# A change to a kernel

A Trainium2 kernel in raw Bass. Each change is traced through the code before it is run; then its result is given, and at the end why.

## The inputs

From the reference program:

~~~python
D_MODEL = 2048
BATCH = 1
SEQ = 256
DEPTH = 1
DEC_BATCH = 8
DEC_SEQ = 16
PAST_LEN = 256
CHUNK = 64
SWA_WIDTH = D_MODEL // 2
GLA_WIDTH = D_MODEL - SWA_WIDTH
SWA_HEAD_DIM = 64
SWA_HEADS = SWA_WIDTH // SWA_HEAD_DIM
SWA_KV_HEADS = max(1, SWA_HEADS // 8)
SWA_GROUP = SWA_HEADS // SWA_KV_HEADS
WINDOW = 128
WINDOW_CHUNKS = WINDOW // CHUNK
BAND = (WINDOW_CHUNKS + 1) * CHUNK
GLA_HEADS = 4
GLA_DV = GLA_WIDTH // GLA_HEADS
GLA_DK = GLA_DV // 2
GLA_GATE_RANK = 16
GLA_GATE_NORM = 16.0
GLA_BLOCK = 16
N_GROUPS = 4
EXPERTS_PER_GROUP = 8
N_EXPERTS = N_GROUPS * EXPERTS_PER_GROUP
TOP_K = 2
EXPERT_HIDDEN = D_MODEL // 4
MOE_BLOCK = 128
N_MOD = 6
EPS = 1e-6
NEG_INF = -1e30
IN_SIZES = (SWA_HEADS * SWA_HEAD_DIM, SWA_KV_HEADS * SWA_HEAD_DIM, SWA_KV_HEADS * SWA_HEAD_DIM,
            GLA_HEADS * GLA_DK, GLA_HEADS * GLA_DK, GLA_HEADS * GLA_DV, GLA_HEADS * GLA_DV,
            GLA_GATE_RANK)
D_IN = sum(IN_SIZES)
~~~

The reference program's inputs, by name, type and shape:

~~~text
x_prompt: float32 [1, 256, 2048]
x_sample: float32 [8, 16, 2048]
cache_swa_k: float32 [1, 8, 128, 2, 64]
cache_swa_v: float32 [1, 8, 128, 2, 64]
state_gla: float32 [1, 8, 4, 128, 256]
c_prompt: float32 [1, 2048]
c_sample: float32 [8, 2048]
g_mix_norm: float32 [1, 2048]
g_ffn_norm: float32 [1, 2048]
w_ada: float32 [1, 2048, 12288]
b_ada: float32 [1, 12288]
w_in: float32 [1, 2048, 4368]
attn_sinks: float32 [1, 16]
w_gla_gate: float32 [1, 16, 512]
b_gla_gate: float32 [1, 512]
g_gla_norm: float32 [1, 256]
w_out: float32 [1, 2048, 2048]
w_router_group: float32 [1, 2048, 4]
b_router_group: float32 [1, 4]
w_router_expert: float32 [1, 2048, 32]
b_router_expert: float32 [1, 32]
w_expert_gate: float32 [1, 32, 2048, 512]
w_expert_up: float32 [1, 32, 2048, 512]
w_expert_down: float32 [1, 32, 512, 2048]
g_final: float32 [2048]
~~~

## The kernel

This version passes the check below. Parts that the changes do not touch are left out, as marked.

~~~python
from contextlib import ExitStack
import concourse.bass as bass
from concourse import mybir
from concourse.alu_op_type import AluOpType as ALU
ACT = mybir.ActivationFunctionType
AX = mybir.AxisListType
F32 = mybir.dt.float32
I32 = mybir.dt.int32
U32 = mybir.dt.uint32
P = 128
D = 2048
KC = D // P
NT = 3
TOK = NT * P
NMOD = 6
DEC_B, DEC_T = 8, 16
WIN, CHUNK, HD = 128, 64, 64
SWA_H, SWA_KV = 16, 2
DK, DV, GH, GB = 128, 256, 4, 16
NE, GRP, EPG = 32, 4, 8
HID = 512
W = 64
NOVER = 2 * TOK // W
QN = 512
EPS = 1e-6
BIG = 4096.0
NEG = -1e30
COL_KV, COL_QB, COL_VB, COL_AB = 1024, 1280, 2304, 4352
PRE = 8
RING = 12
U_ADA0 = 0
U_KVA = 2 * KC
U_T = U_KVA + 3
U_V = U_T + 48
U_OUT = U_V + 48
U_MOE = U_OUT + 16
UE = 12
def wait_count(eng, sem, n):
    if not isinstance(n, int) or n > 0:
        eng.wait_ge(sem, n)
def peeled(eng, body, times, chain=None, per=0):
    body(0)
    if chain:
        chain.loop_from_one(per)
    with eng.Fori(1, times) as i:
        if chain:
            chain.enter(i, per)
        body(i)
        if chain:
            chain.leave(times)
class Chain:
    def __init__(self, eng, sem):
        self.eng, self.sem, self.n, self.extra, self.at = eng, sem, 0, 0, 0
    def __call__(self, ins):
        ins.then_inc(self.sem, 1)
        self.n += 1
        self.eng.wait_ge(self.sem, self.extra + self.n)
    def count(self, ins):
        ins.then_inc(self.sem, 1)
        self.n += 1
    def wait(self):
        self.eng.wait_ge(self.sem, self.extra + self.n)
    def loop_from_one(self, per):
        self.n -= per
    def enter(self, i, per):
        self.at, self.per, self.extra = self.n, per, i * per
    def leave(self, times):
        assert self.n - self.at == self.per, (self.n - self.at, self.per)
        self.n, self.extra = self.at + times * self.per, 0
def encoder_step(nc, A, O, stop_at=99):
    with ExitStack() as ctx:
        def sb(name, shape, dt=F32):
            return ctx.enter_context(nc.sbuf_tensor(name, shape, dt))
        def sem(name):
            return ctx.enter_context(nc.semaphore(name))
        ring = sb("ring", [P, RING * D])
        xbuf = sb("xbuf", [P, NT * D])
        hbuf = sb("hbuf", [P, KC * TOK])
        zbuf = sb("zbuf", [P, 16 * TOK])
        dbuf = sb("dbuf", [P, 2 * D])
        kva = sb("kva", [P, NT, 256])
        modr = sb("modr", [P, NMOD, QN])
        low = sb("low", [P, 1024])
        abT = low[:, 0:TOK]
        wgate = low[:, 512:1024]
        gheadb = sb("gheadb", [P, DV])
# ... lines 87 to 98 left out
        rs = sb("rs", [P, 3, 4])
        rt = low[:, 0:NT * 256].rearrange("p (t c) -> p t c", t=NT)
        gtab = sb("gtab", [P, NE + 1])
        stab = sb("stab", [P, NE])
        dest_i = sb("dest_i", [P, 2 * NT], I32)
        tok_i = sb("tok_i", [P, 2 * NT], I32)
        gate = sb("gate", [P, 2, NT])
        ov_f = hbuf[0:1, 4096:5120]
        ov_i = sb("ov_i", [1, 64], I32)
        cur = sb("cur", [P, 8, 1], I32)
        gcur, scur, ocur_i = cur[:, 0:2, :], cur[:, 2:4, :], cur[:, 4, :]
        ocur = stat[:, 56:60].unsqueeze(2)
        bank = [ctx.enter_context(nc.psum_tensor(f"bank{i}", [P, QN], F32)) for i in range(8)]
        h2_dram = nc.dram_tensor("h2_rows", (2 * TOK, D // 2), F32, kind="Internal").ap()
        y_dram = nc.dram_tensor("y_rows", (4 * TOK, D // 2), F32, kind="Internal").ap()
        slots_dram = nc.dram_tensor("slot_table", (NE * TOK + P, 1), I32, kind="Internal").ap()
        def unit(s):
            return ring[:, s * D:(s + 1) * D]
# ... lines 117 to 142 left out
        PT = dbuf[:, 3072:4096].rearrange("p (u n) -> p u n", u=2)
# ... lines 144 to 149 left out
        AT = arena[:, 4096:4608]
# ... lines 151 to 156 left out
        kflat = kva[:, :, :].rearrange("p t c -> p (t c)")
        wr = kflat[:, 0:576].rearrange("p (k c) -> p k c", k=KC)
        br = kflat[:, 576:612]
        tab_a = hbuf[:, 5120:5152].bitcast(I32)
        tab_f = hbuf[:, 5152:5248].rearrange("p (q e) -> p q e", q=3)
        gbc = dbuf[:, :].rearrange("p (q c) -> p q c", q=2)
        mul_tmp = zbuf[:, 0:1536].rearrange("p (u c) -> p u c", u=NT)
        h2 = [zbuf[:, 2048:4096], zbuf[:, 4096:6144]]
        sq_tmp = zbuf[:, 2048:6144]
        x1_parts = stat[:, 8:20].rearrange("p (t b) -> p t b", t=NT)
        xg = [zbuf[:, 1024 * u:1024 * u + 1024] for u in range(2)]
        xeT = [zbuf[:, 2048 + 1024 * u:3072 + 1024 * u].rearrange("p (c q s) -> p c q s", c=8, q=2)
               for u in range(2)]
        ysb = [zbuf[:, 4096 + 1024 * u:5120 + 1024 * u] for u in range(2)]
        sg = [hbuf[:, 256 * u:256 * u + 256] for u in range(2)]
        hid = [hbuf[:, 512 + 256 * u:768 + 256 * u] for u in range(2)]
        hidT = [hbuf[:, 1024 + 256 * u:1280 + 256 * u].rearrange("p (c q s) -> p c q s", c=2, q=2)
                for u in range(2)]
        gfin = hbuf[:, 2048:4096]
        yk = [ring[:, 4096 * t:4096 * t + 4096].rearrange("p (k d) -> p k d", k=2) for t in range(NT)]
        sqf = ring[:, 12288:14336]
        loaded = [sem(f"loaded{s}") for s in range(RING)]
        unit_used = sem("unit_used")
        x_in, c_in, small_in, cache_in, bias_in = (sem(n) for n in ("x_in", "c_in", "small_in", "cache_in", "bias_in"))
        ident_ready, gate_zero, consts = sem("ident_ready"), sem("gate_zero"), sem("consts")
        c_exp, cT_ps, cT_sb = sem("c_exp"), sem("cT_ps"), sem("cT_sb")
        xsq, xn, xT_ps, xT_sb = sem("xsq"), sem("xn"), sem("xT_ps"), sem("xT_sb")
        mods, modT_ps, modT_sb = sem("mods"), sem("modT_ps"), sem("modT_sb")
        h_prompt, h_sample = sem("h_prompt"), sem("h_sample")
        ev_a, ev_v = sem("ev_a"), sem("ev_v")
        kv_out, vnew_in = sem("kv_out"), sem("vnew_in")
        kdup_sb, kT_ps, kT_sb = sem("kdup_sb"), sem("kT_ps"), sem("kT_sb")
        sc_ps, sc_sb, nm_sb, p_exp, p_sb = sem("sc_ps"), sem("sc_sb"), sem("nm_sb"), sem("p_exp"), sem("p_sb")
        pT_ps, pT_sb, o_ps, o_sb = sem("pT_ps"), sem("pT_sb"), sem("o_ps"), sem("o_sb")
        lg_ps, lg_abs, lg_ln, lg_sb = sem("lg_ps"), sem("lg_abs"), sem("lg_ln"), sem("lg_sb")
        cum_ps, cum_exp, qk_sb, a_ps, a_sb = sem("cum_ps"), sem("cum_exp"), sem("qk_sb"), sem("a_ps"), sem("a_sb")
        s_in = [sem("s_in0"), sem("s_in1")]
        s_st = [sem("s_st0"), sem("s_st1")]
        kv_ps, s_new, inter, sp_out = sem("kv_ps"), sem("s_new"), sem("inter"), sem("sp_out")
        osq, r_exp, og_sb, ogT_ps, ogT_sb = sem("osq"), sem("r_exp"), sem("og_sb"), sem("ogT_ps"), sem("ogT_sb")
        gbc_ps, gbc_sb = sem("gbc_ps"), sem("gbc_sb")
        x_in2, x1, x1sq, x1sum = sem("x_in2"), sem("x1"), sem("x1sq"), sem("x1sum")
        bc_ps, h2_v = sem("bc_ps"), sem("h2_v")
        h2_out = [sem("h2_out0"), sem("h2_out1"), sem("h2_out2")]
        h2T_ps, h2T_sb, logit_ps = sem("h2T_ps"), sem("h2T_sb"), sem("logit_ps")
        g_exp, rank_rdy, rank_ps, dest_rdy = sem("g_exp"), sem("rank_rdy"), sem("rank_ps"), sem("dest_rdy")
        slots_init, slots_set, slots_in, tabs = sem("slots_init"), sem("slots_set"), sem("slots_in"), sem("tabs")
        ov_rdy, xg_zero, gfin_in = sem("ov_rdy"), sem("xg_zero"), sem("gfin_in")
        gat = [sem("gat0"), sem("gat1")]
        sct = [sem("sct0"), sem("sct1")]
        eT_ps, eT_v, eT_a = sem("eT_ps"), sem("eT_v"), sem("eT_a")
        gu_ps, gu_exp, hid_sb, hT_ps, hT_sb = sem("gu_ps"), sem("gu_exp"), sem("hid_sb"), sem("hT_ps"), sem("hT_sb")
        y_v, y_a, moe_done, y_gated = sem("y_v"), sem("y_a"), sem("moe_done"), sem("y_gated")
        yk_in = [sem("yk_in0"), sem("yk_in1"), sem("yk_in2")]
        fin_rs, fin_mul = sem("fin_rs"), sem("fin_mul")
        fin_sum, fin_sq, fin_rdy, fin_out = sem("fin_sum"), sem("fin_sq"), sem("fin_rdy"), sem("fin_out")
        rlog, rstd = sem("rlog"), sem("rstd")
        ocur_rdy = sem("ocur_rdy")
        ocur_in, router_in = sem("ocur_in"), sem("router_in")
        ch_v, ch_a, ch_p, ch_r = sem("ch_v"), sem("ch_a"), sem("ch_p"), sem("ch_r")
        w_ada, w_in, w_out = A["w_ada"][0], A["w_in"][0], A["w_out"][0]
        ada_v = w_ada.rearrange("(k p) (m c) -> p k m c", p=P, m=NMOD)
        in_v = w_in.rearrange("(k p) c -> p k c", p=P)
        out_v = w_out.rearrange("(k p) c -> p k c", p=P)
        eg_v = A["w_expert_gate"][0].rearrange("e (k p) f -> p e k f", p=P)
        eu_v = A["w_expert_up"][0].rearrange("e (k p) f -> p e k f", p=P)
        ed_v = A["w_expert_down"][0].rearrange("e (k p) d -> p e k d", p=P)
        st_v = A["state_gla"][0].rearrange("b h k v -> b k h v")
        so_v = O["gla_state_sample"][0].rearrange("b h k v -> b k h v")
        yout = [O["y_prompt"][0, 0:P, :], O["y_prompt"][0, P:2 * P, :],
                O["y_sample"].rearrange("b t d -> (b t) d")]
        y_rows = y_dram.rearrange("(k t p g) c -> t p k (g c)", k=2, t=NT, g=2)
        h2_rows = h2_dram.rearrange("(t p g) c -> t p (g c)", t=NT, g=2)
        H2_STEPS = [(q, t, q) for q in range(4) for t in range(2)] + [(4 + q, 2, q) for q in range(4)]
        LOGIT_BANK = (2, 5, 2)
        GATE_BANKS = ((3, 4, 6, 7), (0, 1, 6, 7))
        def steps_done(n):
            return 2 * n if n <= 4 else 4 + n
        def kv_bank(i, h):
            return (2, 0)[i % 2] + h // 2
        def loads_before(s):
            return len(range(s, U_MOE, PRE)) if s < PRE else 0
        block = ctx.enter_context(nc.Block())
        @block.sync
        def _(sp):
            sp.dma_start(crow[0:1, :], A["c_prompt"]).then_inc(c_in, 16)
            sp.dma_start(crow[1:9, :], A["c_sample"]).then_inc(c_in, 16)
            for t in range(2):
                sp.dma_start(x[:, t, :], A["x_prompt"][0, t * P:(t + 1) * P, :]).then_inc(x_in, 16)
            sp.dma_start(x[:, 2, :], A["x_sample"].rearrange("b t d -> (b t) d")).then_inc(x_in, 16)
            def fetch(n, src, dst=None, shift=0):
                if n >= PRE:
                    sp.wait_ge(unit_used, n - PRE + 1 + shift)
                dst = unit(n % PRE) if dst is None else dst
                sp.dma_start(dst, src).then_inc(loaded[n % PRE], 16)
            def quad(s):
                return unit(s).rearrange("p (k c) -> p k c", k=4)
# ... lines 254 to 262 left out
            for first, col, step in ((U_T, 0, COL_QB), (U_V, COL_VB, 2 * QN)):
                with sp.Fori(0, 2) as a:
                    n = first
                    for b in range(2):
# ... lines 267 to 270 left out
                        for k in range(8 * b, 8 * b + 8):
                            fetch(n, ada_v[:, k, bass.ds(a + (2 if first == U_T else 4), 1), :]
                                  .rearrange("p m c -> p (m c)"), None, 24 * a)
                            n += 1
            with sp.Fori(0, 2) as a:
# ... lines 276 to 325 left out
        def _(pool):
# ... lines 327 to 375 left out
            g.iota(iota_e[:, :], [[1, NE]], base=0, channel_multiplier=0, allow_small_or_imprecise_dtypes=True)
            g.iota(token[:, :, :], [[TOK, 2], [P, NT]], base=0, channel_multiplier=1, allow_small_or_imprecise_dtypes=True)
            link(g.iota(tok_i[:, :], [[TOK, 2], [P, NT]], base=0, channel_multiplier=1))
            link(g.memset(half[0:64, :], 0.0))
            link(g.memset(half[64:128, :], 1.0))
# ... lines 381 to 385 left out
            for q in range(4):
                g.dma_start(bias[32 * q:32 * q + 32, :, :], bv[q:q + 1].broadcast_to([32, NMOD, QN])).then_inc(bias_in, 16)
                g.dma_start(grow[32 * q:32 * q + 32, 0:1, :], gm[q:q + 1].broadcast_to([32, 1, QN])).then_inc(bias_in, 16)
                g.dma_start(grow[32 * q:32 * q + 32, 1:2, :], gf[q:q + 1].broadcast_to([32, 1, QN])).then_inc(bias_in, 16)
            pool.wait_ge(gate_zero, 1)
            for q in range(4):
                g.dma_start(wgate[32 * q:32 * q + 16, :], A["w_gla_gate"][0]).then_inc(small_in, 16)
            g.dma_start(wgate[16:17, :], A["b_gla_gate"]).then_inc(small_in, 16)
            g.dma_start(gheadb[:, :], A["g_gla_norm"].broadcast_to([P, DV])).then_inc(small_in, 16)
            g.dma_start(sinkb[:, :], A["attn_sinks"].broadcast_to([P, SWA_H])).then_inc(small_in, 16)
            sk = A["attn_sinks"].rearrange("a (j h u) -> u h a j", j=SWA_KV, u=2)
            for u in range(2):
                for h in range(4):
                    r = 64 * u + 16 * h
                    g.dma_start(sinks_s[r:r + 16, :], sk[u, h].broadcast_to([16, SWA_KV]),
                                allow_slow_non_contiguous=True).then_inc(small_in, 16)
            ck = A["cache_swa_k"][0].rearrange("b w j c -> w b j c")
# ... lines 403 to 421 left out
            g.dma_start(wr[:, :, GRP:], A["w_router_expert"][0].rearrange("(k p) c -> p k c", p=P)).then_inc(router_in, 16)
            g.dma_start(br[:, 0:GRP], A["b_router_group"].broadcast_to([P, GRP])).then_inc(router_in, 16)
            g.dma_start(br[:, GRP:], A["b_router_expert"].broadcast_to([P, NE])).then_inc(router_in, 16)
            for b in range(DEC_B):
                u = b % 2
# ... lines 427 to 450 left out
            pool.wait_ge(slots_init, 16)
            pool.wait_ge(dest_rdy, 1)
            for c in range(2 * NT):
                g.indirect_dma_start(slots_dram, bass.IndirectOffsetOnAxis(dest_i[:, c:c + 1].bitcast(U32), 0),
                                     tok_i[:, c:c + 1], None).then_inc(slots_set, 16)
            pool.wait_ge(slots_set, 16 * 2 * NT)
            tv = slots_dram[0:NE * TOK].rearrange("(e s) a -> s (e a)", e=NE)
            for q in range(2):
                g.dma_start(tab_a[64 * q:64 * q + 64, :], tv[0:W, :], allow_slow_non_contiguous=True).then_inc(slots_in, 16)
            for t in range(NT):
                pool.wait_ge(h2_out[t], 16)
            pool.wait_ge(logit_ps, NT)
            g.dma_start(gfin, A["g_final"].unsqueeze(0).broadcast_to([P, D])).then_inc(gfin_in, 16)
            for u in range(2):
                link(g.memset(xg[u], 0.0))
            pool.wait_ge(tabs, 1)
            rows_max, pairs_max = pool.to_reg(2 * TOK - 1), pool.to_reg(4 * TOK - 1)
            def settle(c):
                link.count(g.tensor_tensor(stat[0:1, 60 + c:61 + c], stat[0:1, 62:63], stat[0:1, 62:63], ALU.add))
            def gather(idx, u):
                settle(0)
                g.indirect_dma_start(xg[u], None, h2_dram, bass.IndirectOffsetOnAxis(idx.bitcast(U32), 0),
                                     bounds_check=rows_max, oob_is_err=False).then_inc(gat[u], 16)
            def scatter(idx, u):
                settle(1)
                g.indirect_dma_start(y_dram, bass.IndirectOffsetOnAxis(idx.bitcast(U32), 0), ysb[u], None,
                                     bounds_check=pairs_max, oob_is_err=False).then_inc(sct[u], 16)
            link(g.memset(cur[:, :, :], 0))
            def column(out, tab, c):
                link(g.tensor_copy(out, tab[:, bass.ds(c, 1)]))
            column(gcur[:, 0, :], gtab, 0)
            gather(gcur[:, 0, :], 0)
            def expert_rows(i):
                for u in range(2):
                    wait_count(pool, eT_ps, 2 * i + u)
                    column(gcur[:, 1 - u, :], gtab, 2 * i + (u + 1))
                    gather(gcur[:, 1 - u, :], 1 - u)
                    pool.wait_ge(y_v, 2 * i + (u + 1))
                    pool.wait_ge(y_a, 2 * i + (u + 1))
                    column(scur[:, u, :], stab, 2 * i + u)
                    scatter(scur[:, u, :], u)
# ... lines 492 to 498 left out
            with pool.If(n_over > 0):
                with pool.Fori(0, n_over) as i:
                    link.enter(i, 2)
                    at = pool.value_load(ov_i[0:1, bass.ds(i + 1 + NOVER, 1)], min_val=0, max_val=NE * TOK)
                    for q in range(2):
                        g.dma_start(cur[64 * q:64 * q + 64, 4, :], slots_dram[bass.ds(at, W), :]).then_inc(ocur_in, 16)
# ... lines 505 to 525 left out
        def _(pe):
# ... lines 527 to 533 left out
            def x_T(n):
                t, q = n // 4, n % 4
                pe.wait_ge(xn, t + 1)
                if n >= 2:
                    pe.wait_ge(xT_sb, n - 1)
                for k in range(4):
                    last = tr(bank[6 + n % 2][:, k * P:(k + 1) * P], x[:, t, (4 * q + k) * P:(4 * q + k + 1) * P], ident[:, :])
                last.then_inc(xT_ps, 1)
            def landed(n, extra=0):
                pe.wait_ge(loaded[n % PRE], 16 * (n // PRE + 1) + extra)
            def ada(b, n, k, extra=0):
                landed(n, extra)
                for q in range(4):
                    last = mm(bank[b][32 * q:32 * q + 32, :], cT[:, k, :], unit(n % PRE)[:, q * QN:(q + 1) * QN],
                              start=(k == 0), stop=(k == KC - 1))
                last.then_inc(unit_used, 1)
# ... lines 550 to 562 left out
            def h_chunk(k):
                pe.wait_ge(h_prompt, k + 1)
                pe.wait_ge(h_sample, 2 * (k // 4) + 2)
# ... lines 566 to 694 left out
            def gate_logits(t):
                mm(bank[2][:, :], abT[:, t * P:(t + 1) * P], wgate, start=True, stop=True).then_inc(lg_ps, 1)
            def cumulated(t):
                pe.wait_ge(lg_sb, t + 1)
                if t:
                    pe.wait_ge(s_new, 8 * t)
                for h in range(GH):
                    mm(bank[1][:, h * P:(h + 1) * P], lg[:, h * P:(h + 1) * P], tri_les[:, :], start=True, stop=True)
                mm(bank[2][:, :], tri_gts[:, :], lg, start=True, stop=True)
                for h in range(GH):
                    last = tr(bank[3][:, h * P:(h + 1) * P], zT[:, 12 + h, t * P:(t + 1) * P], ident[:, :])
                last.then_inc(cum_ps, 1)
            gate_logits(0)
            cumulated(0)
            for t in range(NT):
# ... lines 710 to 720 left out
                def outer(i):
                    q = slice(32 * (i // 2), 32 * (i // 2) + 32)
                    for h in range(GH):
                        last = mm(bank[kv_bank(i, h)][:, (h % 2) * DV:(h % 2 + 1) * DV], kk[q, i % 2, h * P:(h + 1) * P],
                                  vr[q, 0, t, h * DV:(h + 1) * DV], start=True, stop=True)
                    last.then_inc(kv_ps, 1)
                outer(0)
                for i in range(8):
                    B = 8 * t + i
# ... lines 730 to 735 left out
                    if t < 2:
                        S = Sp[B % 2]
                    else:
                        pe.wait_ge(s_in[u], 16 * (i // 2 + 1))
                        S = Sin[u]
# ... lines 741 to 752 left out
            def spread(m, banks, before):
                for kind in range(2):
                    for q in range(4):
                        if kind:
                            pe.wait_ge(gbc_sb, before + q + 1)
                        r = slice(32 * q, 32 * q + 32)
                        mm(bank[banks[q]][:, :], sel[r, kind, :], modr[r, m, :], start=True, stop=True).then_inc(gbc_ps, 1)
# ... lines 760 to 780 left out
            def spread_norm(n):
                if n == 0:
                    pe.wait_ge(gbc_sb, 8)
                if n == 1:
                    pe.wait_ge(x1, 5)
                if n >= 2:
                    pe.wait_ge(h2_v, steps_done(n - 1))
                r = slice(32 * (n % 4), 32 * (n % 4) + 32)
                b = 6 - 3 * (n % 2)
                mm(bank[b][:, :], sel[r, n // 4, :], modr[r, 4, :], start=True, stop=True)
                mm(bank[b + 1][:, :], sel[r, n // 4, :], modr[r, 3, :], start=True, stop=True).then_inc(bc_ps, 1)
            def logits(t):
                pe.wait_ge(h2T_sb, 8 if t < 2 else 12)
                if t == 2:
                    pe.wait_ge(rank_rdy, 1)
                for k in range(KC):
                    last = mm(bank[LOGIT_BANK[t]][:, 64 * t:64 * t + GRP + NE], hT[:, k, t * P:(t + 1) * P], wr[:, k, :],
                              start=(k == 0), stop=(k == KC - 1))
                last.then_inc(logit_ps, 1)
# ... lines 800 to 815 left out
            logits(2)
            pe.wait_ge(rank_rdy, NT)
            for t in range(NT):
                for b in range(t + 1):
                    mm(bank[5][:, t * NE:(t + 1) * NE], (tri_lt if b == t else ones)[:, :], rt[:, b, 96:128],
                       start=(b == 0), stop=(b == t))
            for b in range(NT):
                last = mm(bank[5][:, 3 * NE:4 * NE], ones[:, :], rt[:, b, 96:128], start=(b == 0), stop=(b == NT - 1))
            last.then_inc(rank_ps, 1)
            pe.wait_ge(h2_v, 12)
            spread(5, GATE_BANKS[1], 8)
            pe.wait_ge(dest_rdy, 1)
            pe.wait_ge(ov_rdy, 1)
            pe.wait_ge(gbc_sb, 16)
            def rows_T(u, e, gat_need):
                pe.wait_ge(gat[u], gat_need)
                for c in range(8):
                    last = tr(bank[c // 4][:, (c % 4) * P:(c % 4 + 1) * P], xg[u][:, c * P:(c + 1) * P], ident[:, :])
                last.then_inc(eT_ps, 1)
            def expert_landed(j, e):
                pe.wait_ge(loaded[j], 16 * loads_before(j) + 16 + e * 16)
# ... lines 837 to 849 left out
            def hidden_T(u, e):
                pe.wait_ge(hid_sb, e + 1)
                for c in range(2):
                    last = tr(bank[4][:, c * P:(c + 1) * P], hid[u][:, c * P:(c + 1) * P], ident[:, :])
                last.then_inc(hT_ps, 1)
            def down(u, e):
                pe.wait_ge(hT_sb, e + 1)
                wait_count(pe, y_v, e)
                wait_count(pe, y_a, e)
                for k in range(4):
                    expert_landed(8 + k, e)
                    for n in range(2):
                        for q in range(2):
                            last = mm(bank[5 + n][64 * q:64 * q + 64, :], hidT[u][:, k % 2, k // 2, :],
                                      unit(8 + k)[:, 1024 * q + QN * n:1024 * q + QN * n + QN],
                                      start=(k == 0), stop=(k == 3))
                    last.then_inc(unit_used, 1)
            rows_T(0, 0, 16)
            def two_experts(i):
                for u in range(2):
                    e = 2 * i + u
                    up(u, e, e + 1)
                    rows_T(1 - u, e + 1, 16 * i + 16 * (1 + u))
                    hidden_T(u, e)
                    down(u, e)
# ... lines 875 to 886 left out
        def _(act):
# ... lines 888 to 890 left out
            def inv_rms(sq, n_done, cols, out, n):
                act.wait_ge(sq, n_done)
                af(rs[:, 0, out], stat[:, cols], ACT.Ln, scale=1.0 / n, bias=stat[:, 45:46]).then_inc(rlog, 1)
                rcount[0] += 1
                act.wait_ge(rlog, rcount[0])
                af(rs[:, 0, out], rs[:, 0, out], ACT.Exp, scale=-0.5).then_inc(rstd, 1)
# ... lines 897 to 918 left out
            with act.Fori(0, 2) as a:
                for b in range(2):
                    act.wait_ge(unit_used, 24 * a + (U_T + 12 * b + 4))
                    for c in range(2):
                        last = cp(zT[:, bass.ds(8 * a + (4 * b + c), 1), :].rearrange("p a n -> p (a n)"), bank[c][:, 0:TOK])
                    last.then_inc(ev_a, 1)
            vflat = xbuf[:, :].rearrange("p (a c) -> p a c", a=2)
# ... lines 926 to 971 left out
            def log1p_exp(t):
                act.wait_ge(lg_abs, t + 1)
                link(af(lg, lg, ACT.Exp, scale=-1.0))
                af(lg, lg, ACT.Ln, bias=1.0).then_inc(lg_ln, 1)
            def cum_exps(t):
                act.wait_ge(cum_ps, t + 1)
                af(ebT, bank[1][:, :], ACT.Exp)
                af(enbT, bank[1][:, :], ACT.Exp, scale=-1.0)
                af(esuf, bank[2][:, :], ACT.Exp).then_inc(cum_exp, 1)
                if t:
                    act.wait_ge(og_sb, t)
                af(silu_r, vr[:, 1, t, :], ACT.Exp, scale=-1.0).then_inc(r_exp, 1)
            log1p_exp(0)
            cum_exps(0)
            for t in range(NT):
                act.wait_ge(inter, 8 * t + 8)
                for h in range(GH):
                    last = af(ogsq[:, (h % 2) * DV:(h % 2 + 1) * DV], bank[4 + h][:, 0:DV], ACT.Square, accum_out=stat[:, 48 + h:49 + h])
                    if h % 2 and h < 3:
                        link(last)
                last.then_inc(osq, 1)
                if t + 1 < NT:
                    log1p_exp(t + 1)
                inv_rms(osq, t + 1, slice(48, 52), slice(0, 4), DV)
                if t + 1 < NT:
                    cum_exps(t + 1)
                for q in range(2):
                    act.wait_ge(ogT_ps, 2 * t + q + 1)
                    cp(hT[:, 8 + 4 * q:12 + 4 * q, t * P:(t + 1) * P], bank[4 + q][:, :].rearrange("p (k c) -> p k c", k=4)).then_inc(ogT_sb, 1)
            act.wait_ge(s_st[0], 64)
            act.wait_ge(s_st[1], 64)
            for n in range(8):
                act.wait_ge(gbc_ps, n + 1)
                cp(gbc[:, n // 4, (n % 4) * QN:(n % 4 + 1) * QN], bank[GATE_BANKS[0][n % 4]][:, :]).then_inc(gbc_sb, 1)
            if stop_at < 4:
                return
            for b in range(4):
                act.wait_ge(x1, b + 2)
                for t in range(NT):
                    n = NT * b + t
                    if n >= 8:
                        act.wait_ge(x1sq, n - 7)
                    af(sq_tmp[:, QN * (n % 8):QN * (n % 8) + QN], x[:, t, QN * b:QN * b + QN], ACT.Square,
                       accum_out=x1_parts[:, t, b:b + 1]).then_inc(x1sq, 1)
            inv_rms(x1sum, 1, slice(0, NT), slice(0, NT), D)
            for s, (_, t, q) in enumerate(H2_STEPS):
                act.wait_ge(h2T_ps, s + 1)
                cp(hT[:, 4 * q:4 * q + 4, t * P:(t + 1) * P], bank[s % 2][:, :].rearrange("p (k c) -> p k c", k=4)).then_inc(h2T_sb, 1)
            for t in range(NT):
                act.wait_ge(g_exp, 2 * t + 1)
                af(rt[:, t, 128:134], rt[:, t, 128:134], ACT.Exp).then_inc(g_exp, 1)
            for n in range(8):
                act.wait_ge(gbc_ps, 8 + n + 1)
                cp(gbc[:, n // 4, (n % 4) * QN:(n % 4 + 1) * QN], bank[GATE_BANKS[1][n % 4]][:, :]).then_inc(gbc_sb, 1)
            def rows_copy(u, n):
                act.wait_ge(eT_ps, n + 1)
                cp(xeT[u][:, 4:8, :, :].rearrange("p c q s -> p (c q s)"), bank[1][:, :]).then_inc(eT_a, 1)
            def exp_gate(u, e):
                act.wait_ge(gu_ps_need(e)[0], gu_ps_need(e)[1])
                af(sg[u], bank[2 + u][:, 0:256], ACT.Exp, scale=-1.0).then_inc(gu_exp, 1)
            def gu_ps_need(e):
                return unit_used, U_MOE + 8 + e * UE
            def y_copy(u, e, sct_need):
                act.wait_ge(hT_ps, e + 1)
                cp(hidT[u].rearrange("p c q s -> p (c q s)"), bank[4][:, 0:256]).then_inc(hT_sb, 1)
                act.wait_ge(unit_used, U_MOE + UE + e * UE)
                wait_count(act, sct[u], sct_need)
                cp(ysb[u][:, QN:2 * QN], bank[6][:, :]).then_inc(y_a, 1)
            for t in range(NT):
                act.wait_ge(h2_out[t], 16)
            rows_copy(0, 0)
            def two_experts(i):
                for u in range(2):
                    e = 2 * i + u
                    exp_gate(u, e)
                    rows_copy(1 - u, e + 1)
                    y_copy(u, e, 16 * i)
            peeled(act, two_experts, NE // 2)
            act.wait_ge(ov_rdy, 1)
            n_over = act.value_load(ov_i[0:1, 0:1], min_val=0, max_val=NOVER)
            with act.If(n_over > 0):
                with act.Fori(0, n_over) as i:
                    rows_copy(0, i + NE + 1)
                    exp_gate(0, i + NE)
                    y_copy(0, i + NE, 16 * 16 + 16 * i)
            with act.Else():
                act.nop()
            act.wait_ge(moe_done, 1)
            for t in range(NT):
                nc.scalar.dma_start(yk[t], y_rows[t]).then_inc(yk_in[t], 16)
            def gated(t):
                act.wait_ge(yk_in[t], 16)
                af(yk[t][:, 0, :], yk[t][:, 0, :], ACT.Copy, scale=gate[:, 0, t:t + 1]).then_inc(y_gated, 1)
            gated(0)
            gated(1)
# ... lines 1067 to 1078 left out
        def _(dve):
            link = Chain(dve, ch_v)
            v = nc.vector
            ts, tt, stt, cp = v.tensor_scalar, v.tensor_tensor, v.scalar_tensor_tensor, v.tensor_copy
            link(v.memset(cT, 0.0))
            v.memset(abT, 1.0)
            v.memset(wgate, 0.0).then_inc(gate_zero, 1)
            def refine(done, cols, out, n):
                y, m, w = (rs[:, q, out] for q in range(3))
                dve.wait_ge(rstd, done)
                link_(ts(m, stat[:, cols], 1.0 / n, EPS, ALU.mult, ALU.add))
                link_(tt(w, y, y, ALU.mult))
                link_(tt(w, w, m, ALU.mult))
                link_(ts(w, w, -0.5, 1.5, ALU.mult, ALU.add))
                link_(tt(y, y, w, ALU.mult))
            link_ = Chain(dve, ch_r)
            dve.wait_ge(c_exp, 1)
            link(ts(ctmp, ctmp, 1.0, None, ALU.add))
            link(v.reciprocal(ctmp, ctmp))
            tt(cT[:, :, 0:9], bank[5][:, 0:9 * KC].rearrange("p (k r) -> p k r", k=KC), ctmp, ALU.mult).then_inc(cT_sb, 1)
            refine(1, slice(0, NT), slice(0, NT), D)
            for t in range(NT):
                ts(x[:, t, :], x[:, t, :], rs[:, 0, t:t + 1], None, ALU.mult).then_inc(xn, 1)
            dve.wait_ge(consts, 1)
            dve.wait_ge(bias_in, 16 * 12)
# ... lines 1104 to 1107 left out
            dve.wait_ge(mods, 2)
            stt(modr[:, 1, :], modr[:, 1, :], 1.0, grow[:, 0, :], ALU.add, ALU.mult).then_inc(mods, 1)
            for m in range(2):
                dve.wait_ge(modT_ps, m + 1)
# ... lines 1112 to 1115 left out
            for q in range(4):
                hs = hT[:, 4 * q:4 * q + 4, 256:384].rearrange("p k (b n) -> p k b n", b=DEC_B)
                for m, op in ((1, ALU.mult), (0, ALU.add)):
                    c = modT[:, m, 4 * q:4 * q + 4, 1:9].unsqueeze(3).broadcast_to([P, 4, DEC_B, DEC_T])
                    tt(hs, hs, c, op).then_inc(h_sample, 1)
                    if m == 1:
# ... lines 1122 to 1124 left out
            for q in range(4):
                last = cp(abT[32 * q:32 * q + 16, :], bank[3][32 * q:32 * q + 16, 0:TOK])
            last.then_inc(ev_v, 1)
            def mod_out(m_first, a, first):
                dve.wait_ge(unit_used, 24 * a + (first + 24))
                m = bass.ds(a + m_first, 1)
                tt(modr[:, m, :].rearrange("p m c -> p (m c)"), bank[4][:, :],
                   bias[:, m, :].rearrange("p m c -> p (m c)"), ALU.add).then_inc(mods, 1)
            with dve.Fori(0, 2) as a:
                for b in range(2):
                    dve.wait_ge(unit_used, 24 * a + (U_T + 12 * b + 4))
                    for c in range(2, 4):
                        last = cp(zT[:, bass.ds(8 * a + (4 * b + c), 1), :].rearrange("p a n -> p (a n)"), bank[c][:, 0:TOK])
                    last.then_inc(ev_v, 1)
                mod_out(2, a, U_T)
# ... lines 1140 to 1145 left out
            dve.wait_ge(mods, NMOD + 1)
            stt(modr[:, 4, :], modr[:, 4, :], 1.0, grow[:, 1, :], ALU.add, ALU.mult).then_inc(mods, 1)
            if stop_at < 2:
                return
# ... lines 1150 to 1159 left out
            for j in range(SWA_KV):
                last = cp(kT2[:, j, :], bank[j][:, 0:TOK])
            dve.wait_ge(ch_a, 1)
            link(last)
            cp(stat[:, 42:43], stat[:, 0:1]).then_inc(kT_sb, 1)
            dve.wait_ge(small_in, 16 * 15)
            def soft_a(s):
# ... lines 1167 to 1170 left out
                if s < 16:
# ... lines 1172 to 1174 left out
                    for u in range(2):
                        last = stt(sS[s % 3][:, u * n:(u + 1) * n], bank[2 * (s % 2) + u][:, 0:n], HD ** -0.5,
                                   band[:, 256 - n:256], ALU.mult, ALU.add)
                else:
                    n = 144
                    sink = sinks_s[:, :]
                    for u in range(2):
                        r = slice(64 * u, 64 * u + 64)
                        last = ts(sS[s % 3][r, 0:2 * n], bank[2 * (s % 2) + u][r, 0:2 * n], HD ** -0.5, None, ALU.mult)
                last.then_inc(sc_sb, 1)
                dve.wait_ge(sc_sb, s + 1)
                link(v.tensor_reduce(st[:, 6:8], sS[s % 3][:, 0:2 * n].rearrange("p (u n) -> p u n", u=2), AX.X, ALU.max))
                link(tt(st[:, 6:8], st[:, 6:8], sink, ALU.max))
                link(ts(st[:, 0:2], st[:, 6:8], -1.0, None, ALU.mult))
                tt(st[:, 2:4], st[:, 0:2], sink, ALU.add).then_inc(nm_sb, 1)
            def soft_b(s):
                st = stat[:, 8 + 8 * (s % 2):16 + 8 * (s % 2)]
                n = (P * (s // 8 + 1)) if s < 16 else 144
                dve.wait_ge(p_exp, s + 1)
                link(tt(st[:, 4:6], st[:, 4:6], st[:, 2:4], ALU.add))
                link(v.reciprocal(st[:, 4:6], st[:, 4:6]))
                for u in range(2):
                    p = sS[s % 3][:, u * n:(u + 1) * n]
                    last = ts(p, p, st[:, 4 + u:5 + u], None, ALU.mult)
                last.then_inc(p_sb, 1)
            for s in range(25):
# ... lines 1201 to 1208 left out
            def gate_abs(t):
                dve.wait_ge(lg_ps, t + 1)
                link(cp(AT, bank[2][:, :]))
                stt(lg, AT, -1.0, AT, ALU.mult, ALU.max).then_inc(lg_abs, 1)
            def log_sigmoid(t):
                dve.wait_ge(lg_ln, t + 1)
                stt(lg, AT, 0.0, lg, ALU.min, ALU.subtract).then_inc(lg_sb, 1)
            gate_abs(0)
            log_sigmoid(0)
            for t in range(NT):
                cols = slice(t * P, (t + 1) * P)
                dve.wait_ge(cum_exp, t + 1)
                for u in range(2):
                    stt(kk[:, u, :], bank[3][:, :], par_col[:, u:u + 1], esuf, ALU.mult, ALU.mult)
                q3 = zT[:, 8:12, cols]
                k3 = zT[:, 12:16, cols]
                e3 = ebT.rearrange("p (h n) -> p h n", h=GH)
                tt(k3, k3, enbT.rearrange("p (h n) -> p h n", h=GH), ALU.mult)
                link(stt(q3, q3, DK ** -0.5, e3, ALU.mult, ALU.mult))
                for u in range(2):
                    tt(qdm[:, u, :, :], q3, par_row[:, u:u + 1, :].broadcast_to([P, GH, P]), ALU.mult)
                cp(dec[:, :, 8 * t:8 * t + 8], ebT.rearrange("p (h b n) -> p h b n", h=GH, b=8)[:, :, :, 15]).then_inc(qk_sb, 1)
                dve.wait_ge(a_ps, t + 1)
                tt(AT.rearrange("p (h n) -> p h n", h=GH), bank[0][:, :].rearrange("p (h n) -> p h n", h=GH),
                   tri_le[:, :].unsqueeze(1).broadcast_to([P, GH, P]), ALU.mult).then_inc(a_sb, 1)
                for i in range(8):
                    B = 8 * t + i
# ... lines 1236 to 1248 left out
                    for h in range(GH):
                        c = slice(h * DV, (h + 1) * DV)
                        last = stt(new[:, c], S[:, c], dec[:, h, B:B + 1], bank[kv_bank(i, h)][:, (h % 2) * DV:(h % 2 + 1) * DV],
                                   ALU.mult, ALU.add)
                    last.then_inc(s_new, 1)
                    if i == 0:
                        dve.wait_ge(r_exp, t + 1)
                        link(ts(silu_r, silu_r, 1.0, None, ALU.add))
                    elif i < 5:
                        c = slice((i - 1) * DV, i * DV)
                        link(v.reciprocal(silu_r[:, c], silu_r[:, c]))
                    elif i == 5:
                        link(tt(silu_r, silu_r, vr[:, 1, t, :], ALU.mult))
                    elif i == 6:
                        r4 = silu_r.rearrange("p (h n) -> p h n", h=GH)
                        link(tt(r4, r4, gheadb[:, :].unsqueeze(1).broadcast_to([P, GH, DV]), ALU.mult))
                if t + 1 < NT:
                    gate_abs(t + 1)
# ... lines 1267 to 1271 left out
                for h in range(GH):
                    c = slice(h * DV, (h + 1) * DV)
                    last = stt(og[:, c], bank[4 + h][:, 0:DV], rs[:, 0, h:h + 1], silu_r[:, c], ALU.mult, ALU.mult)
                last.then_inc(og_sb, 1)
            dve.wait_ge(gbc_sb, 8)
# ... lines 1277 to 1285 left out
                        xs = x[:, t, bass.ds(1024 * a + QN * b, QN)]
                        link(tt(mul_tmp[:, t, :], bank[3 * b + t][:, :], g_, ALU.mult))
                        last = tt(xs, xs, mul_tmp[:, t, :], ALU.add)
                    last.then_inc(x1, 1)
                link.leave(2)
            if stop_at < 4:
                return
            dve.wait_ge(x1sq, 4 * NT)
            v.tensor_reduce(stat[:, 0:NT], x1_parts, AX.X, ALU.add).then_inc(x1sum, 1)
            refine(5, slice(0, NT), slice(0, NT), D)
            for s, (n, t, q) in enumerate(H2_STEPS):
                if s == 8:
                    dve.wait_ge(h2_out[0], 16)
                    dve.wait_ge(h2T_ps, 7)
                c = slice(q * QN, (q + 1) * QN)
                b = 6 - 3 * (n % 2)
                dve.wait_ge(bc_ps, n + 1)
                link(stt(h2[t % 2][:, c], x[:, t, c], rs[:, 0, t:t + 1], bank[b][:, :], ALU.mult, ALU.mult))
                tt(h2[t % 2][:, c], h2[t % 2][:, c], bank[b + 1][:, :], ALU.add).then_inc(h2_v, 1)
            dve.wait_ge(router_in, 64)
            for t in range(NT):
                R = rt[:, t, :]
                dve.wait_ge(logit_ps, t + 1)
                v.memset(R[:, 4:8], -3e38)
                tt(R[:, 0:4], bank[LOGIT_BANK[t]][:, 64 * t:64 * t + 4], br[:, 0:4], ALU.add)
                link(tt(R[:, 8:40], bank[LOGIT_BANK[t]][:, 64 * t + 4:64 * t + 36], br[:, 4:36], ALU.add))
                link(v.max(R[:, 40:48], R[:, 0:8]))
                link(v.max_index(R[:, 48:56].bitcast(U32), R[:, 40:48], R[:, 0:8]))
                link(cp(R[:, 56:57], R[:, 48:49].bitcast(U32)))
                link(ts(R[:, 60:64], iota_e[:, 0:4], R[:, 56:57], None, ALU.is_equal))
                link(ts(R[:, 64:72], R[:, 8:16], R[:, 60:61], None, ALU.mult))
                for q in range(1, 4):
                    link(stt(R[:, 64:72], R[:, 8 + 8 * q:16 + 8 * q], R[:, 60 + q:61 + q], R[:, 64:72], ALU.mult, ALU.add))
                link(v.max(R[:, 72:80], R[:, 64:72]))
                link(v.max_index(R[:, 80:88].bitcast(U32), R[:, 72:80], R[:, 64:72]))
                link(cp(R[:, 88:90], R[:, 80:82].bitcast(U32)))
                link(ts(R[:, 92:93], R[:, 56:57], float(EPG), None, ALU.mult))
                link(ts(R[:, 88:90], R[:, 88:90], R[:, 92:93], None, ALU.add))
                tt(R[:, 132:133], R[:, 73:74], R[:, 72:73], ALU.subtract)
                v.memset(R[:, 133:134], 0.0)
                link(ts(R[:, 128:132], R[:, 0:4], R[:, 40:41], None, ALU.subtract))
                for q in range(2):
                    last = ts(R[:, 160 + 32 * q:192 + 32 * q], iota_e[:, :], R[:, 88 + q:89 + q], None, ALU.is_equal)
                link(last)
                tt(R[:, 96:128], R[:, 160:192], R[:, 192:224], ALU.add).then_inc(rank_rdy, 1)
                v.memset(R[:, 134:136], 0.0).then_inc(g_exp, 1)
                dve.wait_ge(g_exp, 2 * t + 2)
                link(v.tensor_reduce(R[:, 136:137], R[:, 128:132], AX.X, ALU.add))
                link(ts(R[:, 137:138], R[:, 132:133], 1.0, None, ALU.add))
                link(tt(R[:, 136:137], R[:, 136:137], R[:, 137:138], ALU.mult))
                link(v.reciprocal(gate[:, 0, t:t + 1], R[:, 136:137]))
                link(tt(gate[:, 1, t:t + 1], gate[:, 0, t:t + 1], R[:, 132:133], ALU.mult))
            dve.wait_ge(rank_ps, 1)
            for t in range(NT):
                R = rt[:, t, :]
                for q in range(2):
                    link(tt(R[:, 224:256], R[:, 160 + 32 * q:192 + 32 * q], bank[5][:, t * NE:(t + 1) * NE], ALU.mult))
                    link(v.tensor_reduce(R[:, 140 + q:141 + q], R[:, 224:256], AX.X, ALU.add))
                    link(stt(R[:, 142 + q:143 + q], R[:, 88 + q:89 + q], float(TOK), R[:, 140 + q:141 + q], ALU.mult, ALU.add))
                    link(cp(dest_i[:, NT * q + t:NT * q + t + 1], R[:, 142 + q:143 + q]))
            cp(stat[:, 43:44], stat[:, 0:1]).then_inc(dest_rdy, 1)
            cnt = bank[5][0:1, 3 * NE:4 * NE]
            ex, cum, tmp = ov_f[:, 0:32], ov_f[:, 32:64], ov_f[:, 64:96]
            link(v.memset(ex, 0.0))
            for w in range(1, TOK // W):
                link(stt(ex, cnt, float(w * W), ex, ALU.is_gt, ALU.add))
            link(cp(cum, ex))
            for sft in (1, 2, 4, 8, 16):
                link(cp(tmp, cum))
                link(tt(cum[:, sft:32], cum[:, sft:32], tmp[:, 0:32 - sft], ALU.add))
            le = ov_f[:, 128:128 + NOVER * 32].rearrange("p (i e) -> p i e", i=NOVER)
            idx = ov_f[:, 96:96 + NOVER]
            c3 = cum.unsqueeze(1).broadcast_to([1, NOVER, NE])
            i3 = iota_e[0:1, 0:NOVER].unsqueeze(2).broadcast_to([1, NOVER, NE])
            link(tt(le, c3, i3, ALU.is_le))
            res = ov_f[:, 960:1020]
            link(v.tensor_reduce(idx, le, AX.X, ALU.add))
            link(ts(res[:, 1:1 + NOVER], idx, float(NE - 1), None, ALU.min))
            link(tt(le, le, ex.unsqueeze(1).broadcast_to([1, NOVER, NE]), ALU.mult))
            link(v.tensor_reduce(res[:, 1 + NOVER:1 + 2 * NOVER], le, AX.X, ALU.add))
            o = res[:, 1 + NOVER:1 + 2 * NOVER]
            link(tt(o, iota_e[0:1, 0:NOVER], o, ALU.subtract))
            link(ts(o, o, 1.0, float(W), ALU.add, ALU.mult))
            link(stt(o, res[:, 1:1 + NOVER], float(TOK), o, ALU.mult, ALU.add))
            link(cp(res[:, 0:1], cum[:, 31:32]))
            link(cp(ov_i[:, 0:1 + 2 * NOVER], res[:, 0:1 + 2 * NOVER]))
            cp(ov_i[:, 60:61], ov_i[:, 0:1]).then_inc(ov_rdy, 1)
            dve.wait_ge(slots_in, 32)
            f0, f1, f2 = (tab_f[:, q, :] for q in range(3))
            link(cp(f0, tab_a[:, :]))
            link(ts(f1, f0, float(TOK), -float(TOK), ALU.is_ge, ALU.mult))
            link(tt(f1, f1, f0, ALU.add))
            link(ts(f1, f1, 2.0, half[:, 0:1], ALU.mult, ALU.add))
            link(ts(f2, f0, 2.0, half[:, 0:1], ALU.mult, ALU.add))
            cp(gtab[:, 0:NE], f1)
            cp(gtab[:, NE:NE + 1], f1[:, NE - 1:NE])
            link(cp(stab[:, :], f2))
            cp(stat[:, 44:45], stat[:, 0:1]).then_inc(tabs, 1)
            def rows_copy(u, n):
                dve.wait_ge(eT_ps, n + 1)
                cp(xeT[u][:, 0:4, :, :].rearrange("p c q s -> p (c q s)"), bank[0][:, :]).then_inc(eT_v, 1)
            def hidden(u, e):
                dve.wait_ge(gu_exp, e + 1)
                link(ts(sg[u], sg[u], 1.0, None, ALU.add))
                link(v.reciprocal(sg[u], sg[u]))
                link(tt(sg[u], sg[u], bank[2 + u][:, 0:256], ALU.mult))
                tt(hid[u], sg[u], bank[2 + u][:, 256:512], ALU.mult).then_inc(hid_sb, 1)
            def y_copy(u, e, sct_need):
                dve.wait_ge(unit_used, U_MOE + UE + e * UE)
                wait_count(dve, sct[u], sct_need)
                cp(ysb[u][:, 0:QN], bank[5][:, :]).then_inc(y_v, 1)
            rows_copy(0, 0)
            def two_experts(i):
                for u in range(2):
                    e = 2 * i + u
                    hidden(u, e)
                    rows_copy(1 - u, e + 1)
                    y_copy(u, e, 16 * i)
            peeled(dve, two_experts, NE // 2, link, 6)
            n_over = dve.value_load(ov_i[0:1, 0:1], min_val=0, max_val=NOVER)
            with dve.If(n_over > 0):
                with dve.Fori(0, n_over) as i:
# ... lines 1408 to 1410 left out
                    link(cp(a0, ocur_i))
                    link(ts(m0, a0, float(TOK), -float(TOK), ALU.is_ge, ALU.mult))
                    link(tt(m0, m0, a0, ALU.add))
                    link(ts(m0, m0, 2.0, half[:, 0:1], ALU.mult, ALU.add))
                    link(ts(a0, a0, 2.0, half[:, 0:1], ALU.mult, ALU.add))
                    cp(gcur[:, 0, :], m0)
                    cp(scur[:, 0, :], a0).then_inc(ocur_rdy, 1)
# ... lines 1418 to 1425 left out
            def normed(t):
                refine(t + 6, slice(t, t + 1), slice(t, t + 1), D)
                if t < 2:
                    dve.nop().then_inc(fin_rs, 1)
                    return
                stt(x[:, t, :], x[:, t, :], rs[:, 0, t:t + 1], gfin, ALU.mult, ALU.mult).then_inc(fin_rdy, 1)
            for t in range(NT):
                y0, y1 = yk[t][:, 0, :], yk[t][:, 1, :]
                dve.wait_ge(y_gated, t + 1)
                fin(stt(y0, y1, gate[:, 1, t:t + 1], y0, ALU.mult, ALU.add))
                fin(tt(y0, y0, gbc[:, t // 2, :], ALU.mult))
                tt(x[:, t, :], x[:, t, :], y0, ALU.add).then_inc(fin_sum, 1)
# ... lines 1438 to 1440 left out
_INS = ["x_prompt", "x_sample", "cache_swa_k", "cache_swa_v", "state_gla", "c_prompt", "c_sample", "g_mix_norm",
# ... lines 1442 to 1444 left out
_OUTS = [("y_prompt", (1, 256, 2048)), ("y_sample", (8, 16, 2048)), ("swa_k_prompt", (1, 1, 128, 2, 64)),
# ... lines 1446 to 1448 left out
def kernel(**inputs):
# ... lines 1450 to 1455 left out
    for name in _INS:
        a = _np.ascontiguousarray(inputs[name])
        arrays[f"in_{name}"] = a
        ins[name] = nc.dram_tensor(f"in_{name}", a.shape, _mybir.dt.from_np(a.dtype), kind="ExternalInput").ap()
    for name, shape in _OUTS:
        outs[name] = nc.dram_tensor(f"out_{name}", shape, _mybir.dt.float32, kind="ExternalOutput").ap()
# ... lines 1462 to 1465 left out
~~~

## The check

Each version is built for the chip and then run in the instruction-level simulator with its race detector on. The run must end, and the outputs must be finite and agree with the reference within bounds. A version can fail by a data race, a semaphore race, a deadlock, NaN or inf, wrong values, a read of memory that it has not written, or a refusal by the build. The simulator fills memory that was never written with NaN and refuses most reads of bytes that still belong to an earlier tile.

## Change 1, to the kernel above

~~~diff
--- before.py
+++ after.py
@@ -1329,21 +1329,21 @@
                 link(last)
                 tt(R[:, 96:128], R[:, 160:192], R[:, 192:224], ALU.add).then_inc(rank_rdy, 1)
                 v.memset(R[:, 134:136], 0.0).then_inc(g_exp, 1)
-                dve.wait_ge(g_exp, 2 * t + 2)
-                link(v.tensor_reduce(R[:, 136:137], R[:, 128:132], AX.X, ALU.add))
-                link(ts(R[:, 137:138], R[:, 132:133], 1.0, None, ALU.add))
-                link(tt(R[:, 136:137], R[:, 136:137], R[:, 137:138], ALU.mult))
-                link(v.reciprocal(gate[:, 0, t:t + 1], R[:, 136:137]))
-                link(tt(gate[:, 1, t:t + 1], gate[:, 0, t:t + 1], R[:, 132:133], ALU.mult))
             dve.wait_ge(rank_ps, 1)
-            for t in range(NT):
-                R = rt[:, t, :]
-                for q in range(2):
-                    link(tt(R[:, 224:256], R[:, 160 + 32 * q:192 + 32 * q], bank[5][:, t * NE:(t + 1) * NE], ALU.mult))
-                    link(v.tensor_reduce(R[:, 140 + q:141 + q], R[:, 224:256], AX.X, ALU.add))
-                    link(stt(R[:, 142 + q:143 + q], R[:, 88 + q:89 + q], float(TOK), R[:, 140 + q:141 + q], ALU.mult, ALU.add))
-                    link(cp(dest_i[:, NT * q + t:NT * q + t + 1], R[:, 142 + q:143 + q]))
+            picks = rt[:, :, 160:224].rearrange("p t (q e) -> p t q e", q=2)
+            ranks = bank[5][:, 0:NT * NE].rearrange("p (t e) -> p t e", t=NT).unsqueeze(2).broadcast_to([P, NT, 2, NE])
+            link(tt(picks, picks, ranks, ALU.mult))
+            link(v.tensor_reduce(rt[:, :, 140:142], picks, AX.X, ALU.add))
+            link(stt(rt[:, :, 142:144], rt[:, :, 88:90], float(TOK), rt[:, :, 140:142], ALU.mult, ALU.add))
+            link(cp(dest_i[:, :].rearrange("p (q t) -> p t q", q=2), rt[:, :, 142:144]))
             cp(stat[:, 43:44], stat[:, 0:1]).then_inc(dest_rdy, 1)
+            dve.wait_ge(g_exp, 2 * NT)
+            group_sum, pair_sum, second = rt[:, :, 136], rt[:, :, 137], rt[:, :, 132]
+            link(v.tensor_reduce(group_sum, rt[:, :, 128:132], AX.X, ALU.add))
+            link(ts(pair_sum, second, 1.0, None, ALU.add))
+            link(tt(group_sum, group_sum, pair_sum, ALU.mult))
+            link(v.reciprocal(gate[:, 0, :], group_sum))
+            link(tt(gate[:, 1, :], gate[:, 0, :], second, ALU.mult))
             cnt = bank[5][0:1, 3 * NE:4 * NE]
             ex, cum, tmp = ov_f[:, 0:32], ov_f[:, 32:64], ov_f[:, 64:96]
             link(v.memset(ex, 0.0))
~~~

### Trace

1. The hunk, line by line.
 - The five gate operations leave the per-`t` router loop, and `dve.wait_ge(g_exp, 2 * t + 2)` goes with them.
 - The rank loop over `t` and `q` becomes four operations. `picks` is `rt[:, :, 160:224]` as [P,3,2,32], and `ranks` is `bank[5][:, 0:96]` broadcast over q. The rest touch columns 140:142, 142:144 and 88:90, and `dest_i` permuted.
 - After `dest_rdy` come a new `dve.wait_ge(g_exp, 2 * NT)`, that is 6, and five gate operations over `rt` columns 128:132, 132, 136, 137 and `gate[:, 0, :]`, `gate[:, 1, :]`.

2. Operand legality of the multiply. `tt(picks, picks, ranks, ALU.mult)` has three free dims per operand: strides 256, 32, 1 for `picks`, and 32, 0, 1 for `ranks`. The unchanged `tt(hs, hs, c, op)` uses the same rank, [P,4,8,16] with a broadcast operand. Only one tensor input is in PSUM, within the limit of one that the Trainium skill's PSUM page sets for VectorE. The output equals an input element for element, so no shifted overlap arises. Legal.

3. The rank values. For t=1, q=1 the new product multiplies the one-hot at columns 192:224 of token tile 1 by `bank[5][:, 32:64]`. The old code used `160 + 32*q` and `t*NE:(t+1)*NE`, the same slices. The reduce over X gives [P,3,2] into columns 140 and 141 of each tile. `rt[:, :, 88:90] * 384 +` that goes to 142:144. The numbers match.

4. `dest_i[:, :].rearrange("p (q t) -> p t q", q=2)` maps (t, q) to column 3q+t, which is the old `NT * q + t`. The last pair, t=2 and q=1, lands in column 5. All six columns are written, the copy is linked, and only then does `cp(stat[:, 43:44], ...)` raise `dest_rdy`. The pool waits `dest_rdy` before it reads them.

5. Does overwriting the one-hots destroy something still wanted? The TensorE rank matmuls read `rt[:, b, 96:128]`, not 160:224. The DVE's own sum into 96:128 raises `rank_rdy`, PE waits `rank_rdy` 3 before the matmuls, and DVE waits `rank_ps` 1 before `picks` changes. No later printed line reads 160:224. That question is closed by `dve.wait_ge(rank_ps, 1)`.

6. Bank 5. `logits(1)` writes its columns 64:100, and the rank matmuls later write 0:128. DVE's read for t=1 precedes its second `rank_rdy`, and PE waits for the third. `spread(5, GATE_BANKS[1], 8)` uses banks 0, 1, 6 and 7. PE then waits `ov_rdy` before expert work, so `down`, which writes bank 5, cannot reach it while `cnt` is being read. No conflict.

7. Shapes of the gate part. `rt[:, :, 136]` is [P,3] with stride 256. The reduce of [P,3,4] over X gives [P,3]. `gate[:, 0, :]` is [P,3]. Each operation is wrapped in `link`, so each result is waited for before the next one reads it. DVE's wait for 6 needs all three DVE increments and all three ACT increments: 3 + 3 = 6 with no surplus. Hence every Exp has landed before columns 128:133 are read.

8. Now `g_exp` itself, which two engines increment. DVE does `v.memset(R[:, 134:136], 0.0).then_inc(g_exp, 1)` once per t. ACT does `act.wait_ge(g_exp, 2 * t + 1)`, then an Exp on `rt[:, t, 128:134]` with `.then_inc(g_exp, 1)`. Thresholds on ACT are 1, 3, 5.
 Before the change the trips alternated: DVE gives 1, ACT waits 1 and gives 2, DVE waits 2 and gives 3 for t=1, ACT waits 3, and so on. Each value had exactly one maker.

9. The same run after the change. DVE at t=0 gives one increment and goes on to t=1 with only `dve.wait_ge(logit_ps, t + 1)` in front. Does that wait bring in Exp 0? For t=1, `logits(1)` waits `h2T_sb` 8. For t=2, `logits(2)` waits `h2T_sb` 12 and `rank_rdy` 1. The `h2T_sb` increments are ACT copies issued before the Exp loop, and `rank_rdy` is raised by DVE. So nothing ties DVE's second or third increment to ACT's first.

10. Middle trip, ACT's wait for 3. It can be met by DVE's first and second increments plus ACT's first. It can also be met by DVE's three increments while Exp 0 is still in flight, because ACT's wait does not itself wait for its own earlier Exp to complete. Two different sets of increments reach the threshold, and DVE's third is unordered with that wait. In the old code `dve.wait_ge(g_exp, 2 * t + 2)` excluded this; it is gone.

11. Does the ambiguity harm data? ACT supplies at most one increment before trip 1, so 3 implies at least two from DVE, and tile 1's columns are written. For the wait of 5, ACT supplies at most two, so all three from DVE are in. The bytes of each Exp are therefore prepared by counting, and the values would come out right. The counting argument does not identify which increment meets the wait.

12. Deadlock check: ACT's 1, 3 and 5 are all reached, since DVE's three increments no longer depend on ACT and ACT adds its own two before the wait for 5. DVE then reaches 6. PE's waits on `dest_rdy`, `ov_rdy` and `gbc_sb` 16 come from DVE and ACT streams that both proceed. No cycle. The chain `link` counts in Python, and `peeled(..., link, 6)` is relative, so fewer earlier links disturb nothing.

13. Weighing. Shapes, values, banks and termination hold. The one fault is `g_exp`: two engines now raise it without mutual order, and `act.wait_ge(g_exp, 3)` can be met by different increments. The check lists a semaphore race as a failure even where bytes are safe, and the unordered increments exist on any schedule of the program. The remaining doubt is whether the detector credits the counting of step 11. The forecast is a semaphore race on `g_exp`, at ACT's second wait.

Verdict before the run: it fails with a semaphore race (chance of passing: 14 in 100).

### Result

The version failed with a semaphore race.

~~~text
SemaphoreRace: DVE (I-5672) increments semaphore 185:g_exp from 4 to 5 and is not ordered after Activation (I-4244)'s wait for it >= 3, which can be met by Activation (I-4242) (incremented it to 2) and also by this update: on hardware the wait may pass after either.
~~~

## Trying a fix

Step 10 found it: ACT's `wait_ge(g_exp, 3)` is I-4244, Activation I-4242 brought `g_exp` to 2, and DVE's I-5672, taking it from 4 to 5, is its unordered rival. Each direction can have its own single-engine count; DVE's `rank_rdy` already supplies one, after the Exp inputs.

~~~diff
--- before.py
+++ after.py
@@ -1019,5 +1019,5 @@
                 cp(hT[:, 4 * q:4 * q + 4, t * P:(t + 1) * P], bank[s % 2][:, :].rearrange("p (k c) -> p k c", k=4)).then_inc(h2T_sb, 1)
             for t in range(NT):
-                act.wait_ge(g_exp, 2 * t + 1)
+                act.wait_ge(rank_rdy, t + 1)
                 af(rt[:, t, 128:134], rt[:, t, 128:134], ACT.Exp).then_inc(g_exp, 1)
             for n in range(8):
@@ -1329,5 +1329,4 @@
                 link(last)
                 tt(R[:, 96:128], R[:, 160:192], R[:, 192:224], ALU.add).then_inc(rank_rdy, 1)
-                v.memset(R[:, 134:136], 0.0).then_inc(g_exp, 1)
             dve.wait_ge(rank_ps, 1)
             picks = rt[:, :, 160:224].rearrange("p t (q e) -> p t q e", q=2)
@@ -1338,5 +1337,5 @@
             link(cp(dest_i[:, :].rearrange("p (q t) -> p t q", q=2), rt[:, :, 142:144]))
             cp(stat[:, 43:44], stat[:, 0:1]).then_inc(dest_rdy, 1)
-            dve.wait_ge(g_exp, 2 * NT)
+            dve.wait_ge(g_exp, NT)
             group_sum, pair_sum, second = rt[:, :, 136], rt[:, :, 137], rt[:, :, 132]
             link(v.tensor_reduce(group_sum, rt[:, :, 128:132], AX.X, ALU.add))
~~~

DVE alone raises `rank_rdy`, to 1, 2 and 3, after writing columns 128:134 of each tile; ACT alone raises `g_exp`, to 3, the new DVE threshold. Later increments follow the counted ones on the same engine. The removed memset filled columns 134:136, which no printed line reads. The batched gate work stays. The remaining risks are a use of `g_exp` or those columns in a left-out line, or a second fault behind the first; both look small. Chance of passing: 90 in 100.

The patched version passed the check.

The run confirms that one raiser per semaphore ends the race and that the batched rank and gate work passes; the patched version was not run on a chip. The patch cures the fault: ACT's waits count only DVE's `rank_rdy`, and DVE's wait counts only ACT's `g_exp`. It gives up only the fill of columns 134:136; no part of the change is undone. The three hunks were tested only together.

## Why change 1 failed

For a wait for at least a count, an increment that it did not count, and by which it can also be met, is safe only if ordered after the wait or after the increments that it counted. Before the change, `dve.wait_ge(g_exp, 2 * t + 2)` gave that order in every trip; change 1 hoisted it out of the loop.

By the code's counting a chip's data would likely be unharmed (not run), as step 11 counts it.

The trace in hindsight. The forecast was right. Steps 8 to 10 decided it. Step 12 is false where it says "DVE's three increments no longer depend on ACT": they still need `logit_ps`, and `logits(t)` waits `h2T_sb` 8 or 12, raised by ACT copies. Only dependence on the Exps is gone, as step 9 had it; the no-cycle conclusion stands. Step 5's "No later printed line reads 160:224" is false as worded: the next line, `v.tensor_reduce(rt[:, :, 140:142], picks, AX.X, ALU.add)`, reads those columns. It wants the products there and not the one-hots, so step 5's conclusion stands. Step 13's doubt whether counting would be credited is settled: it was not. The patched version keeps the batched arithmetic, so its shapes and `dest_i` mapping pass in the simulator. Steps 9 and 12 took it that the PE lines just before `logits(2)`, 800 to 815, which are left out, add no wait on the Exps; for DVE's third increment the message bears this out.

To carry over. When a per-trip wait is hoisted out of a loop, check whether it ordered two engines that raise one semaphore; under this checker, thresholds that still count correctly fail if a later increment is ordered neither after an earlier wait it could meet nor after the increments which that wait counted.
